# Layer-0 key transposes of the differential attention moved from TensorE and PSUM to VectorE block transposes with a DRAM exchange

A Trainium2 kernel in raw Bass, reviewed for correctness before it was run.

## The reference

~~~python
import math
import jax, jax.numpy as jnp
from jax import lax
import numpy as np
D_MODEL = 1024
BATCH = 1
SEQ = 256
DEPTH = 2
N_A_LAYERS = DEPTH // 2
N_B_LAYERS = DEPTH - N_A_LAYERS
DIFF_HEADS = 8
DIFF_SUB_DIM = D_MODEL // (2 * DIFF_HEADS)
DIFF_V_DIM = 2 * DIFF_SUB_DIM
SWA_Q_HEADS = 16
SWA_KV_HEADS = 2
SWA_HEAD_DIM = D_MODEL // SWA_Q_HEADS
SWA_GROUP = SWA_Q_HEADS // SWA_KV_HEADS
SWA_KV_WIDTH = SWA_KV_HEADS * SWA_HEAD_DIM
WINDOW = 128
BLOCK = 128
D_FF = 2816
ROPE_THETA = 500000.0
ROT_DIM = SWA_HEAD_DIM // 4
NORM_EPS = 1e-5
kernel_name = "yoco_diffattn_swa_sink_macaron"
def rms_norm(x, g):
    xf = x.astype(jnp.float32)
    y = xf * lax.rsqrt(jnp.mean(xf * xf, axis=-1, keepdims=True) + NORM_EPS)
    return (y * g.astype(jnp.float32)).astype(x.dtype)
def rope_tables(positions):
    inv_freq = ROPE_THETA ** (-jnp.arange(0, ROT_DIM, 2, dtype=jnp.float32) / ROT_DIM)
    ang = positions.astype(jnp.float32)[..., None] * inv_freq
    return jnp.cos(ang), jnp.sin(ang)
def apply_partial_rope(x, cos, sin):
    half = cos.shape[-1]
    rot = 2 * half
    bshape = cos.shape[:2] + (1,) * (x.ndim - 3) + (half,)
    c = cos.reshape(bshape).astype(x.dtype)
    s = sin.reshape(bshape).astype(x.dtype)
    x1 = x[..., :half]
    x2 = x[..., half:rot]
    return jnp.concatenate([x1 * c - x2 * s, x2 * c + x1 * s, x[..., rot:]], axis=-1)
def swiglu(x, w_gate, w_up, w_down):
    return (jax.nn.silu(x @ w_gate) * (x @ w_up)) @ w_down
def diff_attention(u, w_qkv, w_o, lq1, lk1, lq2, lk2, g_sub, cos, sin, lambda_init):
    B, S, _ = u.shape
    nblk = S // BLOCK
    qkv = u @ w_qkv
    q, k, v = jnp.split(qkv, [D_MODEL, 2 * D_MODEL], axis=-1)
    q = apply_partial_rope(q.reshape(B, S, DIFF_HEADS, 2, DIFF_SUB_DIM), cos, sin)
    k = apply_partial_rope(k.reshape(B, S, DIFF_HEADS, 2, DIFF_SUB_DIM), cos, sin)
    v = v.reshape(B, S, DIFF_HEADS, DIFF_V_DIM)
    f32 = jnp.float32
    lam = (jnp.exp(jnp.sum(lq1.astype(f32) * lk1.astype(f32)))
           - jnp.exp(jnp.sum(lq2.astype(f32) * lk2.astype(f32))) + lambda_init)
    scale = DIFF_SUB_DIM ** -0.5
    q_blocks = q.reshape(B, nblk, BLOCK, DIFF_HEADS, 2, DIFF_SUB_DIM).transpose(1, 0, 2, 3, 4, 5)
    key_idx = jnp.arange(S)
    def one_block(args):
        q_blk, blk = args
        s = jnp.einsum('bqhcd,bkhcd->bhcqk', q_blk, k).astype(f32) * scale
        q_idx = blk * BLOCK + jnp.arange(BLOCK)
        causal = key_idx[None, :] <= q_idx[:, None]
        p = jax.nn.softmax(jnp.where(causal, s, -jnp.inf), axis=-1)
        a = p[:, :, 0] - lam * p[:, :, 1]
        return jnp.einsum('bhqk,bkhe->bqhe', a.astype(v.dtype), v)
    o = lax.map(one_block, (q_blocks, jnp.arange(nblk)))
    o = o.transpose(1, 0, 2, 3, 4).reshape(B, S, DIFF_HEADS, DIFF_V_DIM)
    o = rms_norm(o, g_sub) * (1.0 - lambda_init)
    return o.reshape(B, S, D_MODEL) @ w_o
def banded(t):
    B, S = t.shape[:2]
    tb = t.reshape(B, S // BLOCK, BLOCK, SWA_KV_HEADS, SWA_HEAD_DIM)
    prev = jnp.concatenate([jnp.zeros_like(tb[:, :1]), tb[:, :-1]], axis=1)
    return jnp.concatenate([prev, tb], axis=2)
def shared_kv(h, g_kv, w_k, b_k, w_v, b_v, cos, sin):
    B, S, _ = h.shape
    u = rms_norm(h, g_kv)
    k = apply_partial_rope((u @ w_k + b_k).reshape(B, S, SWA_KV_HEADS, SWA_HEAD_DIM), cos, sin)
    v = (u @ w_v + b_v).reshape(B, S, SWA_KV_HEADS, SWA_HEAD_DIM)
    return banded(k), banded(v)
def band_mask(nblk):
    i = jnp.arange(BLOCK)[:, None]
    j = jnp.arange(2 * BLOCK)[None, :]
    dist = i + BLOCK - j
    in_win = (dist >= 0) & (dist < WINDOW)
    has_prev = (jnp.arange(nblk) > 0)[:, None, None]
    return in_win[None] & (has_prev | (j >= BLOCK)[None])
def swa_sink_attention(u, w_q, b_q, sinks, w_o, b_o, k_band, v_band, cos, sin):
    B, S, _ = u.shape
    nblk = S // BLOCK
    q = apply_partial_rope((u @ w_q + b_q).reshape(B, S, SWA_Q_HEADS, SWA_HEAD_DIM), cos, sin)
    q = q.reshape(B, nblk, BLOCK, SWA_KV_HEADS, SWA_GROUP, SWA_HEAD_DIM)
    f32 = jnp.float32
    s = jnp.einsum('bnqhgd,bnkhd->bnhgqk', q, k_band).astype(f32) * (SWA_HEAD_DIM ** -0.5)
    mask = band_mask(nblk)[None, :, None, None]
    s = jnp.where(mask, s, -jnp.inf)
    sink = sinks.astype(f32).reshape(1, 1, SWA_KV_HEADS, SWA_GROUP, 1, 1)
    m = jnp.maximum(jnp.max(s, axis=-1, keepdims=True), sink)
    p = jnp.exp(s - m)
    p = p / (jnp.sum(p, axis=-1, keepdims=True) + jnp.exp(sink - m))
    o = jnp.einsum('bnhgqk,bnkhd->bnqhgd', p.astype(v_band.dtype), v_band)
    return o.reshape(B, S, D_MODEL) @ w_o + b_o
def setup_inputs(seed: int = 0) -> dict:
    key = jax.random.key(seed)
    ks = iter(jax.random.split(key, 40))
    f32 = jnp.float32
    def dense(shape, fan_in):
        return jax.random.normal(next(ks), shape, f32) * (fan_in ** -0.5)
    def gain(shape):
        return 1.0 + 0.02 * jax.random.normal(next(ks), shape, f32)
    def small(shape, s):
        return s * jax.random.normal(next(ks), shape, f32)
    x = jax.random.normal(next(ks), (BATCH, SEQ, D_MODEL), f32)
    offsets = jax.random.randint(next(ks), (BATCH, 1), 0, 4096, dtype=jnp.int32)
    positions = jnp.arange(SEQ, dtype=jnp.int32)[None, :] + offsets
    return {
        "x": x,
        "positions": positions,
        "ln_ffn1": gain((DEPTH, D_MODEL)),
        "ffn1_w_gate": dense((DEPTH, D_MODEL, D_FF), D_MODEL),
        "ffn1_w_up": dense((DEPTH, D_MODEL, D_FF), D_MODEL),
        "ffn1_w_down": dense((DEPTH, D_FF, D_MODEL), D_FF),
        "ln_mix": gain((DEPTH, D_MODEL)),
        "ln_ffn2": gain((DEPTH, D_MODEL)),
        "ffn2_w_gate": dense((DEPTH, D_MODEL, D_FF), D_MODEL),
        "ffn2_w_up": dense((DEPTH, D_MODEL, D_FF), D_MODEL),
        "ffn2_w_down": dense((DEPTH, D_FF, D_MODEL), D_FF),
        "a_w_qkv": dense((N_A_LAYERS, D_MODEL, 3 * D_MODEL), D_MODEL),
        "a_w_o": dense((N_A_LAYERS, D_MODEL, D_MODEL), D_MODEL),
        "a_lambda_q1": small((N_A_LAYERS, DIFF_SUB_DIM), 0.1),
        "a_lambda_k1": small((N_A_LAYERS, DIFF_SUB_DIM), 0.1),
        "a_lambda_q2": small((N_A_LAYERS, DIFF_SUB_DIM), 0.1),
        "a_lambda_k2": small((N_A_LAYERS, DIFF_SUB_DIM), 0.1),
        "a_subln": gain((N_A_LAYERS, DIFF_V_DIM)),
        "b_w_q": dense((N_B_LAYERS, D_MODEL, D_MODEL), D_MODEL),
        "b_b_q": small((N_B_LAYERS, D_MODEL), 0.02),
        "b_sinks": small((N_B_LAYERS, SWA_Q_HEADS), 0.5),
        "b_w_o": dense((N_B_LAYERS, D_MODEL, D_MODEL), D_MODEL),
        "b_b_o": small((N_B_LAYERS, D_MODEL), 0.02),
        "kv_norm": gain((D_MODEL,)),
        "kv_w_k": dense((D_MODEL, SWA_KV_WIDTH), D_MODEL),
        "kv_b_k": small((SWA_KV_WIDTH,), 0.02),
        "kv_w_v": dense((D_MODEL, SWA_KV_WIDTH), D_MODEL),
        "kv_b_v": small((SWA_KV_WIDTH,), 0.02),
        "final_norm": gain((D_MODEL,)),
    }
def reference(x, positions, ln_ffn1, ffn1_w_gate, ffn1_w_up, ffn1_w_down, ln_mix, ln_ffn2,
              ffn2_w_gate, ffn2_w_up, ffn2_w_down, a_w_qkv, a_w_o, a_lambda_q1, a_lambda_k1,
              a_lambda_q2, a_lambda_k2, a_subln, b_w_q, b_b_q, b_sinks, b_w_o, b_b_o,
              kv_norm, kv_w_k, kv_b_k, kv_w_v, kv_b_v, final_norm):
    cos, sin = rope_tables(positions)
    h = x
    k_band = None
    v_band = None
    for layer in range(DEPTH):
        h = h + 0.5 * swiglu(rms_norm(h, ln_ffn1[layer]), ffn1_w_gate[layer],
                             ffn1_w_up[layer], ffn1_w_down[layer])
        u = rms_norm(h, ln_mix[layer])
        if layer < N_A_LAYERS:
            a = layer
            lambda_init = 0.8 - 0.6 * math.exp(-0.3 * layer)
            h = h + diff_attention(u, a_w_qkv[a], a_w_o[a], a_lambda_q1[a], a_lambda_k1[a],
                                   a_lambda_q2[a], a_lambda_k2[a], a_subln[a], cos, sin,
                                   lambda_init)
        else:
            b = layer - N_A_LAYERS
            h = h + swa_sink_attention(u, b_w_q[b], b_b_q[b], b_sinks[b], b_w_o[b], b_b_o[b],
                                       k_band, v_band, cos, sin)
        h = h + 0.5 * swiglu(rms_norm(h, ln_ffn2[layer]), ffn2_w_gate[layer],
                             ffn2_w_up[layer], ffn2_w_down[layer])
        if layer == N_A_LAYERS - 1:
            k_band, v_band = shared_kv(h, kv_norm, kv_w_k, kv_b_k, kv_w_v, kv_b_v, cos, sin)
    return rms_norm(h, final_norm)
_drawn_inputs = setup_inputs
def setup_inputs(seed=0):
    import zlib
    import numpy as np
    out = dict(_drawn_inputs(seed))
    spreads = {}
    factors = {'ln_ffn1': 4.238,
     'ln_ffn2': 6.343,
     'a_subln': 4.293,
     'b_b_q': 8.0,
     'b_sinks': 28.689,
     'b_b_o': 31.84,
     'kv_norm': 8.0,
     'kv_b_k': 59.708,
     'kv_b_v': 35.688,
     'final_norm': 7.506}
    for name, (base, spread) in spreads.items():
        noise = np.random.default_rng([zlib.crc32(name.encode()), seed]).standard_normal(out[name].shape)
        drawn = base * np.exp(spread * noise) if base else spread * noise
        out[name] = __import__('jax').numpy.asarray(drawn.astype(out[name].dtype))
    for name, factor in factors.items():
        out[name] = (out[name] * factor).astype(out[name].dtype)
    return out
~~~

## The kernel before

This version passed the check below.

Parts that the change does not touch are left out, as marked.

~~~python
import math
from contextlib import ExitStack
import numpy as np
import concourse.bass as bass
from concourse import mybir
F32 = mybir.dt.float32
F32R = mybir.dt.float32r
BF16 = mybir.dt.bfloat16
I32 = mybir.dt.int32
ALU = mybir.AluOpType
ACT = mybir.ActivationFunctionType
AX = mybir.AxisListType
P = 128
D = 1024
SEQ = 256
FF = 2816
KT = D // P
NPOS = SEQ // P
BANK = 512
UNIT = 2048
UNITS_HELD = 4
CH = 256
N_CHUNK = FF // CH
FT = FF // P
GU_UNITS = 2 * N_CHUNK
DN_UNITS = FT // 2
FFN_UNITS = GU_UNITS + DN_UNITS
H_BLOCKS = N_CHUNK // 2
H_READS = 4
HEADS = 8
HD = 64
ROT = 16
KVW = 128
EPS = 1e-5
THETA = 500000.0
LAMBDA_INIT = 0.8 - 0.6 * math.exp(-0.3 * 0)
SCALE = HD ** -0.5
MASKED = -3.0e38
U_FFN1_0 = 0
U_QKV = U_FFN1_0 + FFN_UNITS
U_WO_A = U_QKV + 12
U_FFN2_0 = U_WO_A + 4
U_KV = U_FFN2_0 + FFN_UNITS
U_FFN1_1 = U_KV + 1
U_WQ = U_FFN1_1 + FFN_UNITS
U_WO_B = U_WQ + 4
U_FFN2_1 = U_WO_B + 4
N_UNITS = U_FFN2_1 + FFN_UNITS
VECS = ["b_b_q", "b_b_o", "final_norm"]
VEC_RING = 3
# ... lines 51 to 79 left out
def trunk(nc, a, out):
    with ExitStack() as ctx:
        def sb(name, shape, dt=F32):
            return ctx.enter_context(nc.sbuf_tensor(name, shape, dt))
        def sem(name):
            return ctx.enter_context(nc.semaphore(name))
# ... lines 86 to 90 left out
        with nc.sbuf_tensor("att_1", [P, FT * SEQ], F32) as att_1:
            pass
        hT_hi = sb("hT_hi", [P, FT, SEQ], F32R)
        with nc.sbuf_tensor("att_2", [P, FT * SEQ], F32) as att_2:
# ... lines 95 to 127 left out
        rstd = sb("rstd", [P, NPOS])
        mhalf = sb("mhalf", [P, HEADS])
        negm = sb("negm", [P, NPOS, HEADS, 2])
        den = sb("den", [P, NPOS, HEADS, 2])
        rden = sb("rden", [P, NPOS, HEADS, 2])
        sink_e = sb("sink_e", [P, NPOS, HEADS, 2])
        coef = sb("coef", [P, NPOS, HEADS])
        oss = sb("oss", [P, NPOS, HEADS])
        oms = sb("oms", [P, NPOS, HEADS])
        orstd = sb("orstd", [P, NPOS, HEADS])
        kvb = shared[:, 0:512].rearrange("p (t n) -> p t n", t=NPOS)
        kdup = shared[:, 512:1024].rearrange("p (t g e d) -> p t g e d", t=NPOS, g=2, e=2)
        kT_b = shared[:, 1024:1536].rearrange("p (g s) -> p g s", g=2)
        a_mix = shared[:, 0:1024].rearrange("p (r n) -> p r n", r=2)
        lams = vec[:, 2, 0:4 * HD].rearrange("p (i d) -> p i d", i=4)
        lamp = vec[:, 2, 4 * HD:6 * HD].rearrange("p (i d) -> p i d", i=2)
        q_a = att_1[:, 0:2 * D].rearrange("p (t n) -> p t n", t=NPOS)
        k_a = att_1[:, 2 * D:4 * D].rearrange("p (t n) -> p t n", t=NPOS)
        v_a = att_2[:, 0:2 * D].rearrange("p (t n) -> p t n", t=NPOS)
        first_rows = shared[0:KT, 0:P]
        first = shared[:, P:P + KT]
        gain_rows = shared[0:6 * KT, 1024:1024 + P]
        turned = [silu[:, pos, :, :].rearrange("p j n -> p (j n)") for pos in range(NPOS)]
        bounce = nc.dram_tensor("h_bounce", (NPOS, P, BANK), F32).ap()
        landed = [xn[:, pos, 0:BANK] for pos in range(NPOS)]
        x_turned = [[silu[:, pos, :, :].rearrange("p j n -> p (j n)"), h[:, pos, :]] for pos in range(NPOS)]
        x_bounce = nc.dram_tensor("x_bounce", (NPOS, 2, P, BANK), F32).ap()
        x_landed = [[xn[:, pos, BANK * j:BANK * (j + 1)] for j in range(2)] for pos in range(NPOS)]
        last_turned = [h[:, pos, CH:2 * CH] for pos in range(NPOS)]
        last_bounce = nc.dram_tensor("h_last_bounce", (NPOS, P, CH), F32).ap()
        last_landed = [xn[:, pos, BANK:BANK + CH] for pos in range(NPOS)]
        qT = att_2[:, 2 * D:4 * D].rearrange("p (k s) -> p k s", k=HEADS)
        kT_a = [f[:, 4 * D:5 * D].rearrange("p (k s) -> p k s", k=HEADS // 2) for f in (att_1, att_2)]
        pT = att_1[:, 0:2 * D].rearrange("p (r n) -> p r n", r=2)
        kv_xn = h[:, :, :].rearrange("p a n -> p (a n)")
        probs = [silu[:, :, :, :].rearrange("p a b n -> p (a b n)"),
                 h[:, :, :].rearrange("p a n -> p (a n)")]
        bank = [ctx.enter_context(nc.psum_tensor(f"bank{b}", [P, BANK], F32)) for b in range(8)]
        s_x = [sem(f"s_x{i}") for i in range(2 * NPOS)]
        s_pos = sem("s_pos")
        s_small = sem("s_small")
        s_raw = [sem(f"s_raw{i}") for i in range(UNITS_HELD)]
# ... lines 170 to 194 left out
        s_last_turned = [sem(f"s_last_turned{i}") for i in range(NPOS)]
        s_last_bounced = [sem(f"s_last_bounced{i}") for i in range(NPOS)]
        s_last_hT = [sem(f"s_last_hT{i}") for i in range(NPOS)]
        s_last_lo = [sem(f"s_last_lo{i}") for i in range(NPOS)]
        s_gain_rows = sem("s_gain_rows")
        s_x_turned = [sem(f"s_x_turned{i}") for i in range(NPOS)]
        s_x_bounced = [[sem(f"s_x_bounced{i}{j}") for j in range(2)] for i in range(NPOS)]
        s_x_landed = [[sem(f"s_x_landed{i}{j}") for j in range(2)] for i in range(NPOS)]
        s_land_hi = [sem(f"s_land_hi{i}") for i in range(NPOS)]
        s_y = sem("s_y")
        s_y_hi = sem("s_y_hi")
        s_y_lo = [sem(f"s_y_lo{i}") for i in range(NPOS)]
        s_hipart = sem("s_hipart")
        s_o_hi = sem("s_o_hi")
        s_wo_half = sem("s_wo_half")
        s_unit_half = sem("s_unit_half")
        s_ss = sem("s_ss")
        s_rstd = sem("s_rstd")
        s_xn = sem("s_xn")
        s_dve = sem("s_dve")
        s_pool = sem("s_pool")
        s_rope = sem("s_rope")
        s_negm = sem("s_negm")
        s_exp = sem("s_exp")
# ... lines 219 to 246 left out
        ROUNDS = rounds(0) + rounds(1)
# ... lines 248 to 253 left out
        NORMS = ["ln_ffn1_0", "ln_mix_0", "ln_ffn2_0", "kv_norm", "ln_ffn1_1", "ln_mix_1", "ln_ffn2_1",
                 "final_norm"]
        RAW = ["ln_mix_0", "ln_ffn2_0", "kv_norm", "ln_ffn1_1", "ln_mix_1", "ln_ffn2_1"]
        MOVES = ["ln_mix_0", "ln_ffn2_0", "kv_norm", "ln_mix_1", "ln_ffn2_1"]
        FIRST_MOVES = ["ln_mix_0", "ln_mix_1", "ln_ffn2_1"]
        def move_no(name, pos):
            return (FIRST_MOVES if pos == 0 else MOVES).index("kv_norm" if name == "ln_ffn1_1" else name)
        SECOND_ORDER = ["ln_mix_0", "ln_ffn2_0", "ln_ffn1_1", "kv_norm", "ln_mix_1", "ln_ffn2_1"]
# ... lines 262 to 282 left out
        def y_of(name, j):
            whole_rows = kv_xn if name == "kv_norm" else xn[:, 0, :]
            return whole_rows[:, BANK * j:BANK * (j + 1)]
        def rstd_count(name, pos):
# ... lines 287 to 292 left out
        def w_parts(u):
            if u == U_KV:
                return [f[:, KT:2 * KT, :].rearrange("p k s -> p (k s)") for f in (hT_hi, hT_lo)]
            return [f[:, slot(u), :] for f in (w_hi, w_lo)]
        def half_no(pos, j):
            return NPOS * pos + j + 1
        ROTATED = {"q_a": 0, "k_a": 2 * NPOS, "q_b": 4 * NPOS}
        HALVED = [U_QKV + 2, U_QKV + 3, U_FFN2_1 + 2, U_FFN2_1 + 3]
        def rotated(what, pos, j):
            return ROTATED[what] + half_no(pos, j)
        def qk_bank(which, pos, j):
            return acc(1, j) if (which, pos) == (1, 1) else 4 + 2 * (pos if which == 0 else 0) + j
        def o_bank(layer, pos, j):
            return (((acc(0, 0), acc(1, 1)), (4, 6)), ((acc(0, 0), acc(1, 1)), (acc(1, 0), 6)))[layer][pos][j]
        def o_count(layer, pos, j):
            return 2 * NPOS * layer + half_no(pos, j)
        def kv_bank(pos):
            return (acc(0, 1), 6)[pos]
        def silu_of(pos, j, g):
            if (pos, g) == (1, N_CHUNK // 2):
                return silu[:, 0, 1, :]
# ... lines 314 to 320 left out
        FILLED_PER_TURN = 2
        taken = {}
        def in_sbuf(eng, key):
            b, n = taken[key]
            eng.wait_ge(s_read[b], n)
        LOOP_TURNS = 3
        TABLES = 5
# ... lines 328 to 331 left out
        FIRST_PARTS = [(0, 1), (1, 2), (2, 4), (4, 6), (6, 8)]
# ... lines 333 to 335 left out
        def _(pe):
# ... lines 337 to 426 left out
            def transposes(srcs, b, key, turn=None):
# ... lines 428 to 431 left out
                note(key, b)
            def tiles(view, j):
                return [view[:, BANK * j + P * i:BANK * j + P * (i + 1)] for i in range(4)]
            def x_transposes(*key):
# ... lines 436 to 558 left out
            def scores(layer, pos, r):
                if layer == 1 and pos == 1 and r == 2:
                    in_sbuf(pe, ("qT_b", 1, 1))
                n, keys = per_bank(pos), P * (pos + 1)
                for b in pair(r):
                    take(b)
                for i in range(n):
                    head = n * r + i
                    for c, b in enumerate(pair(r)):
                        rows = slice(HD * c, HD * (c + 1))
                        kT = kT_a[head // 4][rows, head % 4, 0:keys] if layer == 0 else kT_b[rows, head // 4, 0:keys]
                        mm = nc.tensor.matmul(bank[b][:, keys * i:keys * (i + 1)], qT[rows, head, own(pos)], kT,
                                              start=(i == 0), stop=(i == n - 1), skip_group_check=True)
                        if i == n - 1:
                            fill(mm, ("scores", layer, pos, r, c))
                            note(("scores", layer, pos, r, c), b)
            def p_transposes(layer, pos, r):
                n, nk = per_bank(pos), pos + 1
                if layer == 0:
                    pe.wait_ge(s_mix, round_no(pos, r) + 1)
                    transposes(tiles(a_mix[:, r % 2, :], 0), pair(r)[1], ("pT", 0, pos, r, 1))
                    return
                view = probs[r % 2].rearrange("p (i c k q) -> p i c k q", i=n, c=2, k=nk)
# ... lines 582 to 585 left out
            def values(pos, r):
                n, nk = per_bank(pos), pos + 1
                in_sbuf(pe, ("pT", 0, pos, r, 1))
                if r % (rounds(pos) // 2) == 0:
                    in_sbuf(pe, ("qkv", 2, 2 * r // rounds(pos), pos))
                for i in range(n):
                    head = n * r + i
                    j = head // 4
                    if head % 4 == 0:
                        take(acc(pos, j))
                    for k in range(nk):
                        mm = nc.tensor.matmul(bank[acc(pos, j)][:, KVW * (head % 4):KVW * (head % 4 + 1)],
                                              pT[:, r % 2, P * (nk * i + k):P * (nk * i + k + 1)],
                                              v_a[:, k, KVW * head:KVW * (head + 1)],
                                              start=(k == 0), stop=(k == nk - 1))
                    if head % 4 == 3:
                        fill(mm, ("o", 0, pos, j))
                        note(("o", 0, pos, j), acc(pos, j))
# ... lines 604 to 623 left out
            def o_transposes(pos, j):
                pe.wait_ge(s_on, half_no(pos, j))
                transposes(tiles(xn[:, pos, :], j), o_bank(0, pos, j), ("oT", 0, pos, j))
            def projected(layer, u_wo, i, pos, part=None):
# ... lines 628 to 689 left out
            def q_transposes(pos, j, b):
                pe.wait_ge(s_rope, rotated("q_b", pos, j))
                transposes(tiles(xn[:, pos, :], j), b, ("qT_b", pos, j))
            def warm(n):
                for _ in range(n):
# ... lines 695 to 699 left out
            warm(3)
            def half_transposes(pos, j):
                pe.wait_ge(s_x[2 * pos + j], 16)
                transposes(tiles(x[:, pos, :], j), x_banks(pos)[j], ("xT", "ln_ffn1_0", pos, j))
            half_transposes(0, 0)
            warm(8)
            half_transposes(1, 0)
            warm(4)
            ffn(0, U_FFN1_0, "ln_ffn1_0", "ln_mix_0")
            def qk_transposes(which, pos):
                for j in range(2):
                    pe.wait_ge(s_rope, rotated(("q_a", "k_a")[which], pos, j))
                    transposes(tiles((q_a, k_a)[which][:, pos, :], j), qk_bank(which, pos, j),
                               ("qkT", which, pos, j))
            def qk_ready(pos):
                for which in range(2):
                    for j in range(2):
                        in_sbuf(pe, ("qkT", which, pos, j))
            for part in range(3):
                u0 = U_QKV + 4 * part
                for pos in range(NPOS):
                    for i in range(4):
                        if (part, pos, i) == (2, 1, 3):
                            columns_pass(u0 + i, 1, pos, 1, ("qkv", part, 1), part=0)
                            p_transposes(0, 1, 0)
                            columns_pass(u0 + i, 1, pos, 1, ("qkv", part, 1), part=1)
                        else:
                            columns_pass(u0 + i, i % 2, pos, i // 2, ("qkv", part, i // 2),
                                         name="ln_mix_0" if part == 0 and i < 2 else None)
                        if (part, pos, i) == (1, 0, 3):
                            qk_transposes(0, 0)
                        if (part, pos, i) == (1, 1, 0):
                            qk_transposes(0, 1)
                        if part < 2:
                            continue
                        if (pos, i) == (0, 0):
                            qk_transposes(1, 0)
                        if (pos, i) == (0, 1):
                            qk_ready(0)
                            scores(0, 0, 0)
                            scores(0, 0, 1)
                        if (pos, i) == (0, 2):
                            qk_transposes(1, 1)
                        if (pos, i) == (1, 0):
                            p_transposes(0, 0, 0)
                        if (pos, i) == (1, 1):
                            values(0, 0)
                            p_transposes(0, 0, 1)
                            qk_ready(1)
                            scores(0, 1, 0)
                        if (pos, i) == (1, 2):
                            values(0, 1)
# ... lines 752 to 756 left out
            for pos in range(NPOS):
                for i in range(4):
                    if pos == 0 and i == 2:
                        pe.wait_ge(s_kdup, 2)
                        transposes([kdup[:, t, g, :, :].rearrange("p e d -> p (e d)")
                                    for g in range(2) for t in range(NPOS)], 4, ("kT",))
                    if (pos, i) == (1, 3):
                        columns_pass(U_WQ + i, 1, 1, 1, ("q_b", 1), part=0)
# ... lines 765 to 771 left out
                    if (pos, i) == (1, 0):
                        in_sbuf(pe, ("kT",))
                        in_sbuf(pe, ("qT_b", 0, 0))
                        q_transposes(0, 1, 6)
# ... lines 776 to 784 left out
        def _(sp):
            def load(u, parts, turn=None):
                if u >= UNITS_HELD:
                    n = u - UNITS_HELD + 1
                    sp.wait_ge(s_lo, n if turn is None else turn * UNITS_HELD + n)
                for i, (dst, src) in enumerate(parts):
                    sp.dma_start(dst, src).then_inc(s_raw[slot(u)], 16)
            def h_out(f, pos, g):
                sp.wait_ge(s_turned[pos], block_no(f, g))
                sp.dma_start(bounce[pos], turned[pos]).then_inc(s_bounced[pos], 16)
            def h_in(f, pos, g):
                sp.wait_ge(s_bounced[pos], block_no(f, g) * 16)
                src = bounce[pos].rearrange("(a i) (q n) -> q i a n", a=4, q=H_READS)
                for q in range(H_READS):
                    dst = landed[pos][32 * q:32 * (q + 1), :].rearrange("p (a n) -> p a n", a=4)
                    sp.dma_start(dst, src[q]).then_inc(s_hT[pos], 16)
            def h_last_out(f, pos):
                sp.wait_ge(s_last_turned[pos], f + 1)
                sp.dma_start(last_bounce[pos], last_turned[pos]).then_inc(s_last_bounced[pos], 16)
            def h_last_in(f, pos):
                sp.wait_ge(s_last_bounced[pos], (f + 1) * 16)
                src = last_bounce[pos].rearrange("(a i) (q n) -> q i a n", a=4, q=H_READS)
                for q in range(H_READS):
                    dst = last_landed[pos][32 * q:32 * (q + 1), :].rearrange("p (a n) -> p a n", a=4)
                    sp.dma_start(dst, src[q]).then_inc(s_last_hT[pos], 16)
            def x_moved(name, pos):
                m = move_no(name, pos)
                def out(j):
                    sp.wait_ge(s_x_turned[pos], 2 * m + j + 1)
                    sp.dma_start(x_bounce[pos, j], x_turned[pos][j]).then_inc(s_x_bounced[pos][j], 16)
                if name != "kv_norm":
                    out(0)
                    out(1)
                for j in range(2):
                    if name == "kv_norm":
                        out(j)
                    sp.wait_ge(s_x_bounced[pos][j], 16 * (m + 1))
                    src = x_bounce[pos, j].rearrange("(a i) (q n) -> q i a n", a=4, q=H_READS)
                    for q in range(H_READS):
                        dst = x_landed[pos][j][32 * q:32 * (q + 1), :].rearrange("p (a n) -> p a n", a=4)
                        sp.dma_start(dst, src[q]).then_inc(s_x_landed[pos][j], 16)
            def ffn(f, u0, name, w_gate, w_up, w_down, l, *vectors):
                gate = w_gate[l].rearrange("(k p) f -> p k f", p=P)
# ... lines 828 to 832 left out
                for i, (kt0, kt1) in enumerate(FIRST_PARTS) if f == 0 else ():
                    dst = raw[:, kt0 // 4, BANK * (kt0 % 4):BANK * (kt0 % 4 + kt1 - kt0)].rearrange(
                        "p (k g c) -> p k g c", k=kt1 - kt0, g=2)
                    for g, w in enumerate((gate, up)):
                        if g == 0 or i >= 2:
                            sp.dma_start(dst[:, :, g, :], w[:, kt0:kt1, 0:CH]).then_inc(first_full(i), 16)
                    if i == 1:
                        load_x(1, 0)
# ... lines 841 to 890 left out
                down(6, 7)
                for pos in range(NPOS):
                    h_last_in(f, pos)
                down(*range(8, DN_UNITS))
            def rows(u0, n, w):
                view = w.rearrange("(k p) n -> p k n", p=P)
                for i in range(n):
                    dst = raw[:, slot(u0 + i), :].rearrange("p (k n) -> p k n", k=2)
                    load(u0 + i, [(dst[:, k, :], view[:, 2 * i + k, :]) for k in range(2)])
            def columns(u0, n_chunks, w, name):
                view = w.rearrange("(k p) n -> p k n", p=P)
                for c in range(n_chunks):
                    for half in range(2):
                        u = u0 + 2 * c + half
                        dst = raw[:, slot(u), :].rearrange("p (k n) -> p k n", k=4)
                        load(u, [(dst[:, 2 * i:2 * i + 2, :],
                                  view[:, 4 * half + 2 * i:4 * half + 2 * i + 2, BANK * c:BANK * (c + 1)])
                                 for i in range(2)])
                        if u == u0 + 3:
                            x_moved(name, 0)
                            x_moved(name, 1)
            def vector(name):
                src = {"b_b_q": a["b_b_q"][0:1], "b_b_o": a["b_b_o"][0:1], "final_norm": a["final_norm"].unsqueeze(0)}[name]
                n = VECS.index(name)
                if n == 2:
                    sp.wait_ge(s_lamd, 1)
                sp.dma_start(vec[:, n, :], src.to_broadcast([P, D])).then_inc(s_vec[n], 16)
            def load_x(pos, j):
                cols = slice(BANK * j, BANK * (j + 1))
                sp.dma_start(x[:, pos, cols], a["x"][0, own(pos), cols]).then_inc(s_x[2 * pos + j], 16)
            load_x(0, 0)
            ffn(0, U_FFN1_0, "ln_ffn1_0", a["ffn1_w_gate"], a["ffn1_w_up"], a["ffn1_w_down"], 0)
            columns(U_QKV, 6, a["a_w_qkv"][0], "ln_mix_0")
            rows(U_WO_A, 4, a["a_w_o"][0])
            ffn(1, U_FFN2_0, "ln_ffn2_0", a["ffn2_w_gate"], a["ffn2_w_up"], a["ffn2_w_down"], 0)
            dst = raw[:, slot(U_KV), :].rearrange("p (k g c) -> p k g c", k=KT, g=2)
            load(U_KV, [(dst[:, :, i, :], a[w].rearrange("(k p) n -> p k n", p=P))
                        for i, w in enumerate(("kv_w_k", "kv_w_v"))])
            ffn(2, U_FFN1_1, "kv_norm", a["ffn1_w_gate"], a["ffn1_w_up"], a["ffn1_w_down"], 1, "b_b_q", "b_b_o")
            columns(U_WQ, 2, a["b_w_q"][0], "ln_mix_1")
            rows(U_WO_B, 4, a["b_w_o"][0])
            ffn(3, U_FFN2_1, "ln_ffn2_1", a["ffn2_w_gate"], a["ffn2_w_up"], a["ffn2_w_down"], 1, "final_norm")
            sp.wait_ge(s_xn, 1)
            sp.dma_start(out[0, own(0), :], xn[:, 0, :]).then_inc(s_out, 16)
            sp.wait_ge(s_xn, 2)
            sp.dma_start(out[0, own(1), BANK:D], xn[:, 1, BANK:D]).then_inc(s_out, 16)
            sp.wait_ge(s_out, 16 * 3)
        @block.gpsimd
        def _(pool):
# ... lines 940 to 963 left out
            for i in range(ROT // 2):
                freq = float(np.float32(THETA ** (-2.0 * i / ROT)))
                nc.gpsimd.memset(inv_freq[:, i:i + 1], freq).then_inc(s_pool, 1)
                t.next("pool")
            pool.wait_ge(s_last_hT[1], 16 * H_READS)
            for pos in range(NPOS):
                pool.dma_start(pos_i[:, pos:pos + 1], a["positions"][0, own(pos)].unsqueeze(1)).then_inc(s_pos, 16)
            for i, name in enumerate(("a_lambda_q1", "a_lambda_k1", "a_lambda_q2", "a_lambda_k2")):
                pool.dma_start(lams[:, i, :], a[name][0:1].to_broadcast([P, HD])).then_inc(s_small, 16)
            pool.dma_start(gsub[:, :], a["a_subln"][0:1].to_broadcast([P, KVW])).then_inc(s_small, 16)
            pool.dma_start(sinks[:, :], a["b_sinks"][0:1].to_broadcast([P, 2 * HEADS])).then_inc(s_small, 16)
            for i, name in enumerate(("kv_b_k", "kv_b_v")):
                pool.dma_start(bkv[:, KVW * i:KVW * (i + 1)],
                               a[name].unsqueeze(0).to_broadcast([P, KVW])).then_inc(s_small, 16)
            for i, name in enumerate(RAW):
                src = {"ln_mix_0": a["ln_mix"][0], "ln_ffn2_0": a["ln_ffn2"][0], "kv_norm": a["kv_norm"],
                       "ln_ffn1_1": a["ln_ffn1"][1], "ln_mix_1": a["ln_mix"][1], "ln_ffn2_1": a["ln_ffn2"][1]}[name]
                pool.dma_start(gain_rows[KT * i:KT * (i + 1), :],
                               src.rearrange("(k p) -> k p", p=P)).then_inc(s_gain_rows, 16)
            pool.wait_ge(s_pos, 32)
            link(nc.gpsimd.tensor_copy(pos_f[:, :], pos_i[:, :]))
            for pos in range(NPOS):
                link(nc.gpsimd.tensor_scalar(ang[:, pos, :], inv_freq[:, :], pos_f[:, pos:pos + 1], None, ALU.mult))
            NEAREST = 1.5 * 2.0 ** 23
# ... lines 988 to 994 left out
            PI = 3.1415925
# ... lines 996 to 1017 left out
            def rope(view, n, pos):
# ... lines 1019 to 1021 left out
                if t.last("rope"):
                    pool.wait_ge(s_rope, t.last("rope"))
                nc.gpsimd.tensor_tensor(straight, view[:, :, 0:ROT], c, ALU.mult).then_inc(s_pool, 1)
                t.next("pool")
# ... lines 1026 to 1036 left out
            for which, view in enumerate((q_a, k_a)):
                for pos in range(NPOS):
                    for j in range(2):
                        in_sbuf(pool, ("qkv", which, j, pos))
                        cols = slice(BANK * j, BANK * (j + 1))
                        rope(view[:, pos, cols].rearrange("p (g d) -> p g d", d=HD), HEADS, pos).then_inc(s_rope, 1)
                        t.next("rope")
            def sub_norm_scale(pos, j):
                heads = slice(4 * j, 4 * j + 4)
                pool.wait_ge(s_oss, half_no(pos, j))
                link(nc.gpsimd.tensor_scalar(oms[:, pos, heads], oss[:, pos, heads], 1.0 / (2 * HD), EPS,
                                             ALU.mult, ALU.add))
# ... lines 1049 to 1066 left out
            for pos in range(NPOS):
                for j in range(2):
                    in_sbuf(pool, ("q_b", j, pos))
                    cols = slice(BANK * j, BANK * (j + 1))
                    rope(xn[:, pos, cols].rearrange("p (g d) -> p g d", d=HD), HEADS, pos).then_inc(s_rope, 1)
                    t.next("rope")
            norm_scale(0)
# ... lines 1074 to 1078 left out
        def _(act):
# ... lines 1080 to 1116 left out
            def landed_hi(name, pos, j):
                act.wait_ge(s_x_landed[pos][j], 16 * H_READS * (move_no(name, pos) + 1))
                for kt in range(4 * j, 4 * j + 4):
                    nc.scalar.activation(squares(x_parts(name)[0], pos, kt), landed_tile(pos, kt), ACT.Copy,
                                         scale=gain_column(name, kt)).then_inc(s_land_hi[pos], 1)
            def ffn(f, u0, name, aside=None):
# ... lines 1123 to 1131 left out
                def h_hi(pos, g, turn=0):
                    act.wait_ge(s_hT[pos], (block_no(f, g) + turn) * 16 * H_READS)
                    nc.scalar.activation(hT_hi[:, bass.ds((g + turn) * 4, 4), own(pos)].rearrange("p t (q s) -> p t q s", q=4),
                                         landed[pos].rearrange("p (q t s) -> p t q s", q=4, t=4),
                                         ACT.Copy).then_inc(s_hipart, 1)
                def h_last_hi(pos):
                    act.wait_ge(s_last_hT[pos], (f + 1) * 16 * H_READS)
                    nc.scalar.activation(hT_hi[:, FT - 2:FT, own(pos)].rearrange("p t (q s) -> p t q s", q=4),
                                         last_landed[pos].rearrange("p (q t s) -> p t q s", q=4, t=2),
# ... lines 1141 to 1268 left out
            ffn(0, U_FFN1_0, "ln_ffn1_0", tables)
            boundary(("down", 0), U_QKV, "ln_mix_0")
            def projection(part, pos, j, dst):
                if part == 0:
                    act.wait_ge(s_rstd, rstd_count("ln_mix_0", pos))
                scale = rstd[:, pos:pos + 1]
                if pos == 0:
                    ins = copy_bank(dst, acc(0, j), s_filled, filled["qkv", part, j], scale)
                else:
                    ins = copy_bank(dst, acc(1, j), s_used, U_QKV + 4 * part + 2 * j + 2, scale)
                ins.then_inc(s_read[acc(pos, j)], 1)
            def qk_transposed(which, pos):
                for j in range(2):
                    dst = qT[:, 4 * j:4 * j + 4, own(pos)] if which == 0 else kT_a[j][:, :, own(pos)]
                    transposed(dst, qk_bank(which, pos, j), ("qkT", which, pos, j))
            u_v = U_QKV + 8
            projection(0, 0, 0, q_a[:, 0, 0:BANK])
            landed_hi("ln_mix_0", 1, 0)
            landed_hi("ln_mix_0", 1, 1)
            projection(0, 0, 1, q_a[:, 0, BANK:D])
            split(U_QKV + 4)
            split(U_QKV + 5)
            projection(0, 1, 0, q_a[:, 1, 0:BANK])
            split(U_QKV + 6)
            split(U_QKV + 7)
            projection(0, 1, 1, q_a[:, 1, BANK:D])
            projection(1, 0, 0, k_a[:, 0, 0:BANK])
            projection(1, 0, 1, k_a[:, 0, BANK:D])
            qk_transposed(0, 0)
            split(u_v)
            qk_transposed(0, 1)
            split(u_v + 1)
            projection(1, 1, 0, k_a[:, 1, 0:BANK])
            split(u_v + 2)
            split(u_v + 3)
            projection(1, 1, 1, k_a[:, 1, BANK:D])
            qk_transposed(1, 0)
            projection(2, 0, 0, v_a[:, 0, 0:BANK])
            exps(0, 0, 0)
            qk_transposed(1, 1)
            projection(2, 0, 1, v_a[:, 0, BANK:D])
            exps(0, 0, 1)
            split(U_WO_A)
            p_transposed(0, 0, 0)
            projection(2, 1, 0, v_a[:, 1, 0:BANK])
            p_transposed(0, 0, 1)
            split(U_WO_A + 1)
            exps(0, 1, 0)
            def o_squares(pos, j):
                in_sbuf(act, ("o", 0, pos, j))
                junk_free()
                t.next("oss")
                for head in range(4 * j, 4 * j + 4):
                    ins = nc.scalar.activation(junk[:, KVW * head:KVW * (head + 1)],
                                               xn[:, pos, KVW * head:KVW * (head + 1)], ACT.Square,
                                               accum_out=oss[:, pos, head:head + 1])
                ins.then_inc(s_oss, 1)
            def o_hi(layer, pos, j):
                act.wait_ge(s_filled, filled["oT", layer, pos, j])
                src = bank[o_bank(layer, pos, j)][:, :].rearrange("p (k s) -> p k s", k=4)
                nc.scalar.activation(xT_hi[:, 4 * j:4 * j + 4, own(pos)], src, ACT.Copy).then_inc(s_o_hi, 1)
            def next_phase(layer, u_next, name):
                if layer == 0:
# ... lines 1332 to 1411 left out
            act.wait_ge(s_rstd, rstd_count("final_norm", 1))
            nc.scalar.activation(xn[:, 1, 0:BANK], xn[:, 1, 0:BANK], ACT.Copy, scale=rstd[:, 1:2]).then_inc(s_last, 1)
            act.wait_ge(s_last, 1)
            act.dma_start(out[0, own(1), 0:BANK], xn[:, 1, 0:BANK]).then_inc(s_out, 16)
        @block.vector
        def _(dve):
# ... lines 1418 to 1597 left out
            def maxima(layer, pos, r):
                n, keys = per_bank(pos), P * (pos + 1)
                mask = (mask_a, mask_b)[layer][:, 1 - pos:2, :].rearrange("p b k -> p (b k)")
                if (layer, pos, r) == (0, 0, 0):
# ... lines 1602 to 1606 left out
                    dve.wait_ge(s_filled, filled["pT", layer, 0, r, 1])
                for c, b in enumerate(pair(r)):
                    dve.wait_ge(s_filled, filled["scores", layer, pos, r, c])
                    for i in range(n):
                        head = n * r + i
                        least = -MASKED if layer == 0 else negsink[:, 2 * head + c:2 * head + c + 1]
                        ins = nc.vector.tensor_tensor_reduce(p[:, i, c, :], bank[b][:, keys * i:keys * (i + 1)], mask,
                                                             -SCALE, least, ALU.add, ALU.min, negm[:, pos, head, c:c + 1])
                        ins.then_inc(s_negm if i < n - 1 else s_read[b], 1)
            def combine(pos, r):
                n, keys = per_bank(pos), P * (pos + 1)
                heads = slice(n * r, n * (r + 1))
                dve.wait_ge(s_exp, exp_count(0, pos, r, 1))
                link(nc.vector.reciprocal(rden[:, pos, heads, :], den[:, pos, heads, :]))
                link(nc.vector.scalar_tensor_tensor(out=coef[:, pos, heads], in0=den[:, pos, heads, 0],
                                                    scalar=neglam[:, 0:1], in1=rden[:, pos, heads, 1],
                                                    op0=ALU.mult, op1=ALU.mult))
                p = probs[r % 2].rearrange("p (i c k) -> p i c k", i=n, c=2)
                for i in range(n):
                    head = n * r + i
                    ins = nc.vector.scalar_tensor_tensor(out=a_mix[:, r % 2, keys * i:keys * (i + 1)],
                                                         in0=p[:, i, 1, :], scalar=coef[:, pos, head:head + 1],
                                                         in1=p[:, i, 0, :], op0=ALU.mult, op1=ALU.add)
                ins.then_inc(s_mix, 1)
            def scaled(pos, r):
                n, keys = per_bank(pos), P * (pos + 1)
                heads = slice(n * r, n * (r + 1))
                p = probs[r % 2].rearrange("p (i c k) -> p i c k", i=n, c=2)
                dve.wait_ge(s_esink, round_no(pos, r) + 1)
                for c in range(2):
# ... lines 1637 to 1640 left out
                    nc.vector.tensor_tensor(p[:, :, c, :], p[:, :, c, :],
                                            rden[:, pos, heads, c].unsqueeze(2).to_broadcast([P, n, keys]),
                                            ALU.mult).then_inc(s_scaled, 1)
            def output(pos, j):
# ... lines 1645 to 1652 left out
            def sub_norm(pos, j):
                dve.wait_ge(s_orstd, half_no(pos, j))
                for head in range(4 * j, 4 * j + 4):
                    o = xn[:, pos, KVW * head:KVW * (head + 1)]
# ... lines 1657 to 1728 left out
            first_split(6)
            first_lo(1, 1)
            first_split(7)
            split(2)
            split(3)
            ffn(0, U_FFN1_0, "ln_ffn1_0")
            boundary(("down", 0), U_QKV - 1, U_QKV, "ln_mix_0")
            dve.wait_ge(s_table, TABLES)
            landed_lo("ln_mix_0", 1)
            for i in range(4, 12):
                split(U_QKV + i)
            maxima(0, 0, 0)
            maxima(0, 0, 1)
            combine(0, 0)
            combine(0, 1)
            split(U_WO_A)
            maxima(0, 1, 0)
            output(0, 0)
            split(U_WO_A + 1)
            combine(1, 0)
            output(0, 1)
# ... lines 1750 to 1858 left out
_INS = ["x", "positions", "ln_ffn1", "ffn1_w_gate", "ffn1_w_up", "ffn1_w_down", "ln_mix", "ln_ffn2",
# ... lines 1860 to 1862 left out
def kernel(**inputs):
# ... lines 1864 to 1867 left out
    for name in _INS:
        arr = np.ascontiguousarray(inputs[name])
        arrays[f"in_{name}"] = arr
        args[name] = nc.dram_tensor(f"in_{name}", arr.shape, mybir.dt.from_np(arr.dtype), kind="ExternalInput").ap()
    out = nc.dram_tensor("out_h", (1, SEQ, D), F32, kind="ExternalOutput").ap()
# ... lines 1873 to 1876 left out
~~~

## The change

The change takes the transposes of the roped layer-0 keys off TensorE, PSUM and ScalarE. VectorE transposes each 512-column half of `k_a` in 32x32 blocks into the idle `xn` rows. SP writes that half to `k_bounce` and reads it back, which moves the blocks between partition quadrants and lands them in `k_wide`. The score matmuls then read the keys through a strided view, so two rounds of PE transposes and their PSUM evacuations disappear.

~~~diff
--- before.py
+++ after.py
@@ -152,13 +152,15 @@
         landed = [xn[:, pos, 0:BANK] for pos in range(NPOS)]
         x_turned = [[silu[:, pos, :, :].rearrange("p j n -> p (j n)"), h[:, pos, :]] for pos in range(NPOS)]
         x_bounce = nc.dram_tensor("x_bounce", (NPOS, 2, P, BANK), F32).ap()
         x_landed = [[xn[:, pos, BANK * j:BANK * (j + 1)] for j in range(2)] for pos in range(NPOS)]
+        k_turned = [[xn[:, pos, BANK * j:BANK * (j + 1)] for j in range(2)] for pos in range(NPOS)]
+        k_bounce = nc.dram_tensor("k_bounce", (NPOS, 2, P, BANK), F32).ap()
         last_turned = [h[:, pos, CH:2 * CH] for pos in range(NPOS)]
         last_bounce = nc.dram_tensor("h_last_bounce", (NPOS, P, CH), F32).ap()
         last_landed = [xn[:, pos, BANK:BANK + CH] for pos in range(NPOS)]
         qT = att_2[:, 2 * D:4 * D].rearrange("p (k s) -> p k s", k=HEADS)
-        kT_a = [f[:, 4 * D:5 * D].rearrange("p (k s) -> p k s", k=HEADS // 2) for f in (att_1, att_2)]
+        k_wide = [f[:, 4 * D:5 * D] for f in (att_1, att_2)]
         pT = att_1[:, 0:2 * D].rearrange("p (r n) -> p r n", r=2)
         kv_xn = h[:, :, :].rearrange("p a n -> p (a n)")
         probs = [silu[:, :, :, :].rearrange("p a b n -> p (a b n)"),
                  h[:, :, :].rearrange("p a n -> p (a n)")]
@@ -200,8 +202,11 @@
         s_x_turned = [sem(f"s_x_turned{i}") for i in range(NPOS)]
         s_x_bounced = [[sem(f"s_x_bounced{i}{j}") for j in range(2)] for i in range(NPOS)]
         s_x_landed = [[sem(f"s_x_landed{i}{j}") for j in range(2)] for i in range(NPOS)]
         s_land_hi = [sem(f"s_land_hi{i}") for i in range(NPOS)]
+        s_k_turned = sem("s_k_turned")
+        s_k_bounced = [sem(f"s_k_bounced{j}") for j in range(2)]
+        s_k_landed = [sem(f"s_k_landed{pos}") for pos in range(NPOS)]
         s_y = sem("s_y")
         s_y_hi = sem("s_y_hi")
         s_y_lo = [sem(f"s_y_lo{i}") for i in range(NPOS)]
         s_hipart = sem("s_hipart")
@@ -299,10 +304,10 @@
         ROTATED = {"q_a": 0, "k_a": 2 * NPOS, "q_b": 4 * NPOS}
         HALVED = [U_QKV + 2, U_QKV + 3, U_FFN2_1 + 2, U_FFN2_1 + 3]
         def rotated(what, pos, j):
             return ROTATED[what] + half_no(pos, j)
-        def qk_bank(which, pos, j):
-            return acc(1, j) if (which, pos) == (1, 1) else 4 + 2 * (pos if which == 0 else 0) + j
+        def q_bank(pos, j):
+            return 4 + 2 * pos + j
         def o_bank(layer, pos, j):
             return (((acc(0, 0), acc(1, 1)), (4, 6)), ((acc(0, 0), acc(1, 1)), (acc(1, 0), 6)))[layer][pos][j]
         def o_count(layer, pos, j):
             return 2 * NPOS * layer + half_no(pos, j)
@@ -565,9 +570,13 @@
                 for i in range(n):
                     head = n * r + i
                     for c, b in enumerate(pair(r)):
                         rows = slice(HD * c, HD * (c + 1))
-                        kT = kT_a[head // 4][rows, head % 4, 0:keys] if layer == 0 else kT_b[rows, head // 4, 0:keys]
+                        if layer == 0:
+                            kT = k_wide[head // 4][rows, :].rearrange("p (a t s) -> p t a s", t=4, s=P // 4)
+                            kT = kT[:, head % 4, 0:keys * 4 // P, :]
+                        else:
+                            kT = kT_b[rows, head // 4, 0:keys]
                         mm = nc.tensor.matmul(bank[b][:, keys * i:keys * (i + 1)], qT[rows, head, own(pos)], kT,
                                               start=(i == 0), stop=(i == n - 1), skip_group_check=True)
                         if i == n - 1:
                             fill(mm, ("scores", layer, pos, r, c))
@@ -705,17 +714,16 @@
             warm(8)
             half_transposes(1, 0)
             warm(4)
             ffn(0, U_FFN1_0, "ln_ffn1_0", "ln_mix_0")
-            def qk_transposes(which, pos):
+            def q_transposes_a(pos):
                 for j in range(2):
-                    pe.wait_ge(s_rope, rotated(("q_a", "k_a")[which], pos, j))
-                    transposes(tiles((q_a, k_a)[which][:, pos, :], j), qk_bank(which, pos, j),
-                               ("qkT", which, pos, j))
+                    pe.wait_ge(s_rope, rotated("q_a", pos, j))
+                    transposes(tiles(q_a[:, pos, :], j), q_bank(pos, j), ("qT_a", pos, j))
             def qk_ready(pos):
-                for which in range(2):
-                    for j in range(2):
-                        in_sbuf(pe, ("qkT", which, pos, j))
+                for j in range(2):
+                    in_sbuf(pe, ("qT_a", pos, j))
+                pe.wait_ge(s_k_landed[pos], 2 * H_READS * 16)
             for part in range(3):
                 u0 = U_QKV + 4 * part
                 for pos in range(NPOS):
                     for i in range(4):
@@ -726,21 +734,17 @@
                         else:
                             columns_pass(u0 + i, i % 2, pos, i // 2, ("qkv", part, i // 2),
                                          name="ln_mix_0" if part == 0 and i < 2 else None)
                         if (part, pos, i) == (1, 0, 3):
-                            qk_transposes(0, 0)
+                            q_transposes_a(0)
                         if (part, pos, i) == (1, 1, 0):
-                            qk_transposes(0, 1)
+                            q_transposes_a(1)
                         if part < 2:
                             continue
-                        if (pos, i) == (0, 0):
-                            qk_transposes(1, 0)
                         if (pos, i) == (0, 1):
                             qk_ready(0)
                             scores(0, 0, 0)
                             scores(0, 0, 1)
-                        if (pos, i) == (0, 2):
-                            qk_transposes(1, 1)
                         if (pos, i) == (1, 0):
                             p_transposes(0, 0, 0)
                         if (pos, i) == (1, 1):
                             values(0, 0)
@@ -896,8 +900,19 @@
                 view = w.rearrange("(k p) n -> p k n", p=P)
                 for i in range(n):
                     dst = raw[:, slot(u0 + i), :].rearrange("p (k n) -> p k n", k=2)
                     load(u0 + i, [(dst[:, k, :], view[:, 2 * i + k, :]) for k in range(2)])
+            def k_exchanged(pos):
+                for j in range(2):
+                    sp.wait_ge(s_k_turned, half_no(pos, j))
+                    sp.dma_start(k_bounce[pos, j], k_turned[pos][j]).then_inc(s_k_bounced[j], 16)
+                for j in range(2):
+                    sp.wait_ge(s_k_bounced[j], 16 * (pos + 1))
+                    src = k_bounce[pos, j].rearrange("(a i) (q n) -> q i a n", a=4, q=H_READS)
+                    own_part = k_wide[j][:, BANK * pos:BANK * (pos + 1)]
+                    for q in range(H_READS):
+                        dst = own_part[32 * q:32 * (q + 1), :].rearrange("p (a n) -> p a n", a=4)
+                        sp.dma_start(dst, src[q]).then_inc(s_k_landed[pos], 16)
             def columns(u0, n_chunks, w, name):
                 view = w.rearrange("(k p) n -> p k n", p=P)
                 for c in range(n_chunks):
                     for half in range(2):
@@ -920,9 +935,11 @@
                 sp.dma_start(x[:, pos, cols], a["x"][0, own(pos), cols]).then_inc(s_x[2 * pos + j], 16)
             load_x(0, 0)
             ffn(0, U_FFN1_0, "ln_ffn1_0", a["ffn1_w_gate"], a["ffn1_w_up"], a["ffn1_w_down"], 0)
             columns(U_QKV, 6, a["a_w_qkv"][0], "ln_mix_0")
+            k_exchanged(0)
             rows(U_WO_A, 4, a["a_w_o"][0])
+            k_exchanged(1)
             ffn(1, U_FFN2_0, "ln_ffn2_0", a["ffn2_w_gate"], a["ffn2_w_up"], a["ffn2_w_down"], 0)
             dst = raw[:, slot(U_KV), :].rearrange("p (k g c) -> p k g c", k=KT, g=2)
             load(U_KV, [(dst[:, :, i, :], a[w].rearrange("(k p) n -> p k n", p=P))
                         for i, w in enumerate(("kv_w_k", "kv_w_v"))])
@@ -1276,12 +1293,11 @@
                     ins = copy_bank(dst, acc(0, j), s_filled, filled["qkv", part, j], scale)
                 else:
                     ins = copy_bank(dst, acc(1, j), s_used, U_QKV + 4 * part + 2 * j + 2, scale)
                 ins.then_inc(s_read[acc(pos, j)], 1)
-            def qk_transposed(which, pos):
+            def q_transposed(pos):
                 for j in range(2):
-                    dst = qT[:, 4 * j:4 * j + 4, own(pos)] if which == 0 else kT_a[j][:, :, own(pos)]
-                    transposed(dst, qk_bank(which, pos, j), ("qkT", which, pos, j))
+                    transposed(qT[:, 4 * j:4 * j + 4, own(pos)], q_bank(pos, j), ("qT_a", pos, j))
             u_v = U_QKV + 8
             projection(0, 0, 0, q_a[:, 0, 0:BANK])
             landed_hi("ln_mix_0", 1, 0)
             landed_hi("ln_mix_0", 1, 1)
@@ -1293,20 +1309,18 @@
             split(U_QKV + 7)
             projection(0, 1, 1, q_a[:, 1, BANK:D])
             projection(1, 0, 0, k_a[:, 0, 0:BANK])
             projection(1, 0, 1, k_a[:, 0, BANK:D])
-            qk_transposed(0, 0)
+            q_transposed(0)
             split(u_v)
-            qk_transposed(0, 1)
+            q_transposed(1)
             split(u_v + 1)
             projection(1, 1, 0, k_a[:, 1, 0:BANK])
             split(u_v + 2)
             split(u_v + 3)
             projection(1, 1, 1, k_a[:, 1, BANK:D])
-            qk_transposed(1, 0)
             projection(2, 0, 0, v_a[:, 0, 0:BANK])
             exps(0, 0, 0)
-            qk_transposed(1, 1)
             projection(2, 0, 1, v_a[:, 0, BANK:D])
             exps(0, 0, 1)
             split(U_WO_A)
             p_transposed(0, 0, 0)
@@ -1612,8 +1626,13 @@
                         least = -MASKED if layer == 0 else negsink[:, 2 * head + c:2 * head + c + 1]
                         ins = nc.vector.tensor_tensor_reduce(p[:, i, c, :], bank[b][:, keys * i:keys * (i + 1)], mask,
                                                              -SCALE, least, ALU.add, ALU.min, negm[:, pos, head, c:c + 1])
                         ins.then_inc(s_negm if i < n - 1 else s_read[b], 1)
+            def k_turn(pos, j):
+                dve.wait_ge(s_rope, rotated("k_a", pos, j))
+                nc.vector.transpose(k_turned[pos][j].rearrange("p (q t s) -> p t q s", q=4, t=4),
+                                    k_a[:, pos, BANK * j:BANK * (j + 1)].rearrange("p (t q s) -> p t q s", t=4, q=4)
+                                    ).then_inc(s_k_turned, 1)
             def combine(pos, r):
                 n, keys = per_bank(pos), P * (pos + 1)
                 heads = slice(n * r, n * (r + 1))
                 dve.wait_ge(s_exp, exp_count(0, pos, r, 1))
@@ -1734,10 +1753,16 @@
             ffn(0, U_FFN1_0, "ln_ffn1_0")
             boundary(("down", 0), U_QKV - 1, U_QKV, "ln_mix_0")
             dve.wait_ge(s_table, TABLES)
             landed_lo("ln_mix_0", 1)
-            for i in range(4, 12):
+            for i in range(4, 8):
                 split(U_QKV + i)
+            k_turn(0, 0)
+            k_turn(0, 1)
+            for i in range(8, 12):
+                split(U_QKV + i)
+            k_turn(1, 0)
+            k_turn(1, 1)
             maxima(0, 0, 0)
             maxima(0, 0, 1)
             combine(0, 0)
             combine(0, 1)
~~~

## The check

The check is the build for the chip, then a run in the instruction-level simulator with its race detector on. The run must end, and the outputs must be finite and agree with the reference within bounds. The ways it can end:

A. it passes
B. a data race: two accesses to the same memory (SBUF, PSUM or DRAM) that nothing orders, a PSUM bank conflict among them
C. a semaphore race: a wait that different increments can meet, or an increment or clear that is not ordered with a wait and can change what the wait sees
D. deadlock or hang: instructions wait on each other for ever, whether the build finds the cycle, the simulator stops, or the run times out
E. NaN or inf turns up in an output or on the way
F. wrong values: finite, but they differ from the reference by more than the check allows
G. a read of memory that was never written or still holds another tile's data, or an access out of bounds
H. the build refuses the kernel: no space, an operand or instruction that the hardware rules do not allow, or a check of the builder such as low-precision accumulation
I. the chip stops the program with an error

## The review, before the run

**Layout.** The VectorE page of the Trainium skill says the engine transposes 32x32 blocks only, so the quadrant move must come from the DMA.
- `k_turn` puts `k[32a+i, 128t+32q+s]` at partition `32a+s`, column `128q+32t+i`.
- The read-back `"(a i) (q n) -> q i a n"` places it at partition `32q+s`, column `128a+32t+i` of the 512-column part for `pos`.
- The view `"p (a t s) -> p t a s"` over 1024 columns has eight `a` values. With `t = head % 4` and `0:keys * 4 // P`, it takes 4 or 8 of them, so keys come in order `128*pos + 32a + i`.
- Rows `HD*c` select the sub-head, and `k_wide[head // 4]` matches `j`. The values are moved, not rounded.

**Initialisation of `k_wide`.** Four reads of 32 partitions by 512 columns, for both `j` and both `pos`, cover it fully. Scores for position 0 touch only columns 0 to 511, so the position-1 DMA into 512 to 1023 is disjoint.

**`xn` reuse, before.** `xn` held the `ln_mix_0` landing, read by `landed_hi` on ScalarE and `landed_lo` on VectorE.
- `k_turn` waits `s_rope` at 5 to 8.
- That rope waits for `projection(1, pos, j)`, which follows every `landed_hi("ln_mix_0", ...)` in ScalarE order.
- Those projections also follow the PE passes that consume the low parts. Both readers are finished.

**`xn` reuse, after.** `output(pos, j)` overwrites `xn` from the `values` result. PE reaches `values(0, 0)` only after `qk_ready(0)`, and position 1's scores only after `qk_ready(1)`. Each waits `s_k_landed[pos]`, and SP issues those reads only after the outgoing copies complete on `s_k_bounced`. The DMA source is therefore free.

**`k_wide` over `hT_hi`/`hT_lo`.** It covers tiles 16 to 19. The FFN-0 down matmuls read them before the boundary that produces q and k. The next FFN writes them after attention, as before.

**Counts.**
- `s_k_turned`: VectorE increments in order (0,0), (0,1), (1,0), (1,1), and SP waits 1, 2, 3, 4.
- `s_k_bounced[j]`: waits of 16 then 32. Position 1's copy is issued after position 0's wait, so only one increment can meet each.
- `s_k_landed[pos]`: 2 × 4 × 16 = 128, and PE waits 128, the full total.
- `s_rope`: q uses 1 to 4 and k uses 5 to 8, in Pool's loop order.

**PSUM bookkeeping.** The `which == 1` transposes leave PE and ScalarE together, so `take`, `note` and `s_read` stay paired. Score banks now wait for the q evacuation; `acc(1, j)` waits for its projection.

**Deadlock.** This is the largest ordering change.
- VectorE blocks in `k_turn(0, *)` after splits 4 to 7. The position-0 k projections need only units 4 to 7, so they proceed without splits 8 to 11.
- SP loads units 8 to 11 before `k_exchanged(0)`. The last of those waits only for the split of unit 7.
- `rows(U_WO_A, 4)` waits for splits 8 to 11, which VectorE performs before `k_turn(1, *)`.
- ScalarE's split of unit 11 needs PE's position-1 pass on unit 7, which does not wait for the exchange.
- `k_turn(1, 1)` needs `projection(1, 1, 1)`, which precedes `exps(0, 0, 0)` on ScalarE. `maxima(0, 0, 0)` can therefore follow it.
- PE's `qk_ready(1)` needs SP past the `U_WO_A` loads, which need no split of those units. No cycle closes.

**Operands.** The DMA shapes are [32, 4, 128] on both sides, as in `x_moved`. There is no new SBUF allocation and there are five new semaphores.

**Least trusted place.** The score matmul now pairs a three-dimensional moving operand `[64, a, 32]` with a flat `[128, keys]` output. The element counts agree, but a builder check on exact shapes would refuse it. Next is a left-out line that still names `qk_bank` or `kT_a`; none is visible.

Chances: A 86%, B 4%, C 1%, D 2%, E 0.5%, F 2%, G 0.5%, H 3.5%, I 0.5%.
Forecast: A

## The result

The version passed the check. It also gave the right result on a Trainium2 chip.

## Why

The version passed, so each risky place held in that run. The visible code shows how.

**Layout.** `k_turn` splits a 512-column half of `k_a` as `"p (t q s) -> p t q s"` and writes it as `"p (q t s) -> p t q s"`.
- Element (partition 32a+i, column 128t+32q+s) therefore lands at partition 32a+s, column 128q+32t+i.
- VectorE's transpose turns each 32x32 block by itself and does not carry it to another quadrant, so `"(a i) (q n) -> q i a n"` does that on the DRAM side. The element ends at partition 32q+s, column 128a+32t+i.
- The score view `"p (a t s) -> p t a s"`, taken at `head % 4` with 4 or 8 values of `a`, gives the keys in order.
- Naming that view `(t a s)` would take the wrong columns for a head, and position 0's scores at `head % 4` of 2 and 3 would read columns 512 and up, which position 1's DMA writes with nothing to order the two (not run).

**`xn` as staging.** It held the `ln_mix_0` landing.
- `k_turn` waits `rotated("k_a", pos, j)`, which is 5 to 8. That rope follows `projection(1, pos, j)`, which ScalarE runs after both printed `landed_hi("ln_mix_0", 1, ...)` calls.
- VectorE runs `landed_lo("ln_mix_0", 1)` before any `k_turn`.
- Afterwards the attention output uses `xn`. PE computes that output only past `pe.wait_ge(s_k_landed[pos], 2 * H_READS * 16)`. SP issues the reads counted there only after `s_k_bounced`, so the copy out of `xn` has finished.

**Counts.**
- `s_k_landed[pos]` receives 2 × 4 DMAs of 16, and the wait is the full 128. The Trainium skill's page "DMA: Bandwidth & Descriptors" says only a full count shows that all data has landed, and that DMAs in flight on one semaphore can fill each other's partial counts. A wait of 64 would leave a race (not run).
- `s_k_bounced[j]` serves both positions, and the wait is `16 * (pos + 1)`. A fixed 16 would already be met when position 1 arrives, so the read could overtake the write of `k_bounce[1, j]` (not run).

**Order of the engines.** This is where a small move would hang the kernel.
- VectorE runs the splits of `U_QKV + 4` to `U_QKV + 7`, then `k_turn(0, *)`. The key projections need those units split. With `k_turn(0, 0)` ahead of those splits, VectorE would wait for a rope behind a projection whose PE passes need the later splits (not run).
- SP runs all of `columns(U_QKV, 6, ...)`, then `k_exchanged(0)`, then `rows(U_WO_A, 4, ...)`, then `k_exchanged(1)`. The loads of units 8 to 11 wait only for the splits of units 4 to 7.
- ScalarE runs `split(u_v)` and `split(u_v + 1)` before `projection(1, 1, 0)`. With `k_exchanged(1)` ahead of the loads of units 8 and 9, SP would wait for `k_turn(1, 0)`, which comes after VectorE's own splits of those units and needs that projection, and both VectorE and ScalarE would wait for a unit SP had not loaded (not run).

**Operands.** The moving operand became `[64, a, 32]` against a flat `keys`-column output. The build accepted it. Its partitions still come from dim 0 alone, and `a` is a step along the row.

**Not settled.** The bodies of `columns_pass`, `split`, `output` and `take` are not printed, so their waits are inferred from their callers. No run with a part left out is shown, no error margin is printed, and no timing shows whether the change is faster.

## On a chip

The skill's DMA page says that two DMAs on one queue are not ordered and that only the full completion count shows landed data. The code waits for full counts on both legs, and the version did give the right result on a Trainium2 chip; other timings on the chip are not shown.

## The review in hindsight

The forecast was right. The deciding step was to place the new waits in each engine's order: "VectorE blocks in `k_turn(0, *)` after splits 4 to 7", followed by SP loading units 8 to 11 before `k_exchanged(0)`. That argued against a wait cycle among SP, VectorE, ScalarE and PE, where the review saw the largest ordering change.

The layout step carried one element through all three rearrangements with explicit indices, which closed the wrong-value case. The count of 128 and the waits of 16 then 32 closed the semaphore cases.

The place named as least trusted, the three-dimensional moving operand against a flat output, was accepted by the build. Keeping a small chance on it was reasonable, since no printed line or page settles whether the builder compares shapes or only element counts. No real flaw stands out in the steps that can be checked.

## What to carry to other kernels

When a transpose moves from TensorE to VectorE, remember that VectorE only transposes 32x32 blocks; carry one element's indices through the block transpose, the DMA regrouping and the consumer's view. When a new wait enters an in-order engine, list what the engine does after it and check that the awaited event needs none of that. Where several DMAs share a semaphore, wait for the full cumulative total of the DMAs the reader needs, and check whether a later DMA could already be adding to that count.
